# A change to a kernel

A Trainium2 kernel in Tile. Each change is traced through the code before it is run; then its result is given, and at the end why.

## The inputs

From the reference program:

~~~python
D_MODEL = 1024
BATCH = 1
SEQ = 512
DEPTH = 1
N_BRANCH = 3
POOL_WINDOWS = (2, 4, 8, 16)
POOL_WIDTH = D_MODEL // 2
POOL_GROUP = POOL_WIDTH // len(POOL_WINDOWS)
CONV_WIDTH = D_MODEL // 2
CONV_K = 3
HEAD_DIM = 64
ATTN_GROUPS = ((128, 1), (512, 4), (2048, 16))
HEADS_PER_GROUP = 4
N_HEADS = HEADS_PER_GROUP * len(ATTN_GROUPS)
ATTN_WIDTH = N_HEADS * HEAD_DIM
ATTN_OUT = HEADS_PER_GROUP * HEAD_DIM
ATTN_BLOCK = 128
D_FF = 4 * D_MODEL
EPS = 1e-6
MASK_VALUE = -1e30
OFF_POOL = 0
OFF_CONV_B = OFF_POOL + POOL_WIDTH
OFF_CONV_C = OFF_CONV_B + CONV_WIDTH
OFF_CONV_X = OFF_CONV_C + CONV_WIDTH
OFF_Q = OFF_CONV_X + CONV_WIDTH
OFF_K = OFF_Q + ATTN_WIDTH
OFF_V = OFF_K + ATTN_WIDTH
OFF_GATE = OFF_V + ATTN_WIDTH
IN_COLS = OFF_GATE + N_BRANCH * D_MODEL
kernel_name = "hybrid_pool_conv_dilated_attn_block"
_drawn_inputs = setup_inputs
def setup_inputs(seed: int = 0) -> dict:
    key = jax.random.key(seed)
    ks = jax.random.split(key, 17)
    L, D = DEPTH, D_MODEL
    def nrm(k, shape, fan_in):
        return jax.random.normal(k, shape, jnp.float32) * (fan_in ** -0.5)
    def gain(k, shape):
        return 1.0 + 0.02 * jax.random.normal(k, shape, jnp.float32)
    return {
        "x": jax.random.normal(ks[0], (BATCH, SEQ, D), jnp.float32),
        "norm_mix": gain(ks[1], (L, D)),
        "w_in": nrm(ks[2], (L, D, IN_COLS), D),
        "b_gate": 0.01 * jax.random.normal(ks[3], (L, N_BRANCH * D), jnp.float32),
        "pool_mix": nrm(ks[4], (L, len(POOL_WINDOWS), POOL_GROUP, POOL_GROUP), POOL_GROUP),
        "pool_scale": gain(ks[5], (L, POOL_WIDTH)),
        "conv_w": nrm(ks[6], (L, CONV_K, CONV_WIDTH), CONV_K),
        "q_gain": gain(ks[7], (L, HEAD_DIM)),
        "k_gain": gain(ks[8], (L, HEAD_DIM)),
        "w_pool_up": nrm(ks[9], (L, POOL_WIDTH, D), POOL_WIDTH),
        "w_conv_out": nrm(ks[10], (L, CONV_WIDTH, D), CONV_WIDTH),
        "w_attn_up": nrm(ks[11], (L, ATTN_OUT, D), ATTN_OUT),
        "w_o": nrm(ks[12], (L, D, D), D),
        "norm_mlp": gain(ks[13], (L, D)),
        "w_ff1": nrm(ks[14], (L, D, D_FF), D),
        "w_ff2": nrm(ks[15], (L, D_FF, D), D_FF),
    }
def setup_inputs(seed=0):
    import zlib
    import numpy as np
    out = dict(_drawn_inputs(seed))
    spreads = {}
    factors = {'norm_mix': 2.752,
     'b_gate': 21.853,
     'pool_scale': 28.255,
     'q_gain': 30.061,
     'k_gain': 30.652,
     'norm_mlp': 12.317}
    for name, (base, spread) in spreads.items():
        noise = np.random.default_rng([zlib.crc32(name.encode()), seed]).standard_normal(out[name].shape)
        drawn = base * np.exp(spread * noise) if base else spread * noise
        out[name] = __import__('jax').numpy.asarray(drawn.astype(out[name].dtype))
    for name, factor in factors.items():
        out[name] = (out[name] * factor).astype(out[name].dtype)
    return out
~~~

## The kernel

This version passes the check below.

~~~python
from collections import deque
from contextlib import ExitStack
import numpy as np
import concourse.bass as bass
import concourse.bass_isa as bass_isa
import concourse.tile as tile
from concourse import mybir
from concourse._compat import with_exitstack
F32 = mybir.dt.float32
F32R = mybir.dt.float32r
BF16 = mybir.dt.bfloat16
AF = mybir.ActivationFunctionType
OP = mybir.AluOpType
PSUM = bass.MemoryType.PSUM
P = 128
D = 1024
S = 512
KC = D // P
EPS = 1e-6
NEG = -1e30
HD = 64
WINDOWS = (2, 4, 8, 16)
OFF_POOL = 0
OFF_B = 512
OFF_C = 1024
OFF_X = 1536
OFF_Q = 2048
OFF_K = OFF_Q + 768
OFF_V = OFF_K + 768
OFF_G = OFF_V + 768
NFF = 32
AHEAD = 1
FORMS_AHEAD = 2
WARM = 9
STEPS = 2
LONG = (38, 57)
V_NM, V_NF, V_BG, V_PS, V_CW, V_QG, V_KG = 0, 8, 16, 40, 44, 56, 57
NV = 58
C_M0, C_M1, C_M2, C_ID, C_BD, C_IC = 0, 256, 384, 512, 640, 768
NCONST = C_IC + 4 * 16
def z_order():
    def qkv(p):
        return [(n, (g, p), off + (2 * g + p) * P)
                for g in range(3) for n, off in (("q", OFF_Q), ("k", OFF_K), ("v", OFF_V))]
    def conv(i):
        return [(n, i, off + i * P) for n, off in (("cc", OFF_C), ("cx", OFF_X), ("cb", OFF_B))]
    pool = [("pool", g, OFF_POOL + g * P) for g in range(4)]
    z = qkv(0) + conv(0) + conv(1) + qkv(1) + pool + conv(2) + conv(3)
    gates = [[("gate", (n, m), OFF_G + n * D + m * P) for n in range(3)] for m in range(KC)]
    return z, gates
@with_exitstack
def hybrid_layer(ctx: ExitStack, tc: tile.TileContext, xT, wst, pmix, vecs, consts, outT):
    nc = tc.nc
    z, gates = z_order()
    cpool = ctx.enter_context(tc.tile_pool(name="cpool", bufs=1))
    wpool = ctx.enter_context(tc.tile_pool(name="wpool", bufs=3))
    front = ExitStack()
    def right(stack, name, **kw):
        return stack.enter_context(tc.tile_pool(name=name, bufs=1, side="right", **kw))
    zpool = right(front, "zpool")
    apool = right(front, "apool")
    tmps = [apool, 13]
    ps = ctx.enter_context(tc.tile_pool(name="ps", bufs=8, space=PSUM))
    uid = [0]
    def nm(s):
        uid[0] += 1
        return f"{s}_{uid[0]}"
    def bank():
        return ps.tile([P, S], F32, tag="bank", name=nm("bank"))
    def tmp(dt=F32):
        return tmps[0].tile([P, S], dt, tag="tmp", bufs=tmps[1], name=nm("tmp"))
    def act_tile(tag, bufs, dt=F32):
        return apool.tile([P, S], dt, tag=tag, bufs=bufs, name=nm(tag))
    def xs(dt=F32R):
        return act_tile("xs", 16, dt)
    def br(dt=F32R):
        return act_tile("br", 20, dt)
    def mg(dt=F32R):
        return act_tile("mg", 16, dt)
    ahead = deque()
    lp = None
    n_loaded = [0]
    end = [wst.shape[0] - 2 * NFF]
    def raw_unit():
        return wpool.tile([P, 1024], F32, tag="raw", bufs=3, name=nm("raw"))
    def unit():
        while len(ahead) <= AHEAD and n_loaded[0] < end[0]:
            raw = raw_unit()
            nc.sync.dma_start(raw, wst[n_loaded[0]])
            ahead.append(split(raw, lp if n_loaded[0] in LONG else wpool))
            n_loaded[0] += 1
        return ahead.popleft()
    def split(raw, pool):
        hi = pool.tile([P, 1024], F32R, tag="wh", name=nm("wh"))
        lo = pool.tile([P, 1024], F32R, tag="wl", name=nm("wl"))
        nc.scalar.activation(hi, raw, AF.Copy)
        nc.vector.tensor_tensor(lo, raw, hi.bitcast(F32), OP.subtract)
        return hi, lo
    def mm3(out, w, cols, x, start, stop):
        (wh, wl), (xh, xl) = w, x
        nc.tensor.matmul(out, wh[:, cols], xh, start=start, stop=False)
        nc.tensor.matmul(out, wh[:, cols], xl, start=False, stop=False)
        nc.tensor.matmul(out, wl[:, cols], xh, start=False, stop=stop)
    def cols(i):
        return slice(i * P, (i + 1) * P)
    warm = zpool.tile([P, S], BF16, name="warm")
    nc.vector.memset(warm, 0.0)
    wb = bank()
    for _ in range(WARM):
        nc.tensor.matmul(wb, warm[:, :P], warm, start=True, stop=True)
    vec = cpool.tile([P, NV], F32, name="vec")
    nc.scalar.preload_act_table_set("natural_log_exp_and_others")
    raw_x, raw_w = [], []
    for k in range(KC):
        if k % 2 == 0:
            raw_w.append(raw_unit())
        half = slice(512 * (k % 2), 512 * (k % 2) + 512)
        nc.sync.dma_start(raw_w[-1][:, half], wst[k // 2, :, half])
        if k == 0:
            nc.sync.dma_start(vec, vecs)
        t = mg(F32)
        nc.sync.dma_start(t, xT[:, k, :])
        raw_x.append(t)
    n_loaded[0] = KC // 2
    cst = zpool.tile([P, NCONST], F32, name="cst")
    nc.sync.dma_start(cst, consts)
    ident = cst[:, C_ID:C_ID + P]
    ones = cpool.tile([P, P], F32, name="ones")
    nc.vector.memset(ones, 1.0)
    epst = cpool.tile([P, 1], F32, name="epst")
    nc.vector.memset(epst, EPS)
    bd = zpool.tile([P, P], F32R, name="bd")
    def split_gain(raw, gain, on_act):
        hi, lo = xs(), xs()
        if on_act:
            nc.scalar.activation(hi, raw, AF.Copy, scale=gain)
        else:
            nc.vector.tensor_scalar(hi, raw, gain, None, op0=OP.mult)
        nc.vector.scalar_tensor_tensor(lo, raw, gain, hi.bitcast(F32), op0=OP.mult, op1=OP.subtract)
        return hi, lo
    def rsqrt_start(total, n):
        v = tmp()
        nc.scalar.activation(v, total, AF.Identity, scale=1.0 / n, bias=epst)
        y = tmp()
        nc.scalar.activation(y, v, AF.Ln)
        nc.scalar.activation(y, y, AF.Exp, scale=-0.5)
        t = tmp()
        nc.scalar.activation(t, y, AF.Square)
        def newton(out):
            nc.vector.scalar_tensor_tensor(t, t, -0.5, v, op0=OP.mult, op1=OP.mult)
            out = t if out is None else out
            nc.vector.scalar_tensor_tensor(out, t, 1.5, y, op0=OP.add, op1=OP.mult)
            return out
        return newton
    class Rstd:
        def __init__(self):
            self.acc = None
        def add(self, t, eng=None):
            sq = tmp()
            nc.scalar.activation(sq, t, AF.Square)
            if self.acc is None:
                self.acc = sq
            else:
                (eng or nc.gpsimd).tensor_tensor(self.acc, self.acc, sq, OP.add)
        def end(self, name):
            b = bank()
            nc.tensor.matmul(b, ones, self.acc, start=True, stop=True)
            r = (zpool if name == "rstd" else cpool).tile([P, S], F32, name=name)
            return rsqrt_start(b, D)(r)
    first = [bank() for _ in range(4)]
    x = []
    rs1 = Rstd()
    for kk in range(4):
        hi = wpool.tile([P, 1024], F32R, tag="wh", name=nm("wh"))
        lo = wpool.tile([P, 1024], F32R, tag="wl", name=nm("wl"))
        for k2 in range(2):
            k = 2 * kk + k2
            half = slice(512 * k2, 512 * k2 + 512)
            nc.scalar.activation(hi[:, half], raw_w[kk][:, half], AF.Copy)
            x.append(split_gain(raw_x[k], vec[:, V_NM + k:V_NM + k + 1], False))
            tc.keep_in_program_order(nc.vector.tensor_tensor(
                lo[:, half], raw_w[kk][:, half], hi[:, half].bitcast(F32), OP.subtract))
            rs1.add(raw_x[k])
            if k == KC - 1:
                rstd = rs1.end("rstd")
            for i in range(4):
                mm3(first[i], (hi, lo), cols(4 * k2 + i), x[k], k == 0, k == KC - 1)
    nc.scalar.activation(bd, cst[:, C_BD:C_BD + P], AF.Copy)
    def z_matmul(out):
        w = unit()
        for k in range(KC):
            mm3(out, w, cols(k), x[k], k == 0, k == KC - 1)
    side = deque()
    def pump(gens=None):
        for g in list(side) if gens is None else gens:
            if next(g, None) is None:
                side.remove(g)
    def begin(g):
        if next(g, None) is not None:
            side.append(g)
    at = ExitStack()
    atp = right(at, "atp")
    vx = {}
    def perm(ap):
        return ap.rearrange("p (l r) -> p r l", r=4)
    def in_order(ap, g):
        return ap if g == 0 else perm(ap)
    def out_order(ap, g):
        return ap if g == 0 else ap.rearrange("p (r l) -> p r l", r=4)
    def qk_evac(kind, idx, b):
        g, p = idx
        gc = V_QG if kind == "q" else V_KG
        zq = tmp()
        nc.vector.tensor_tensor(zq, b, rstd, OP.mult)
        sq, sqh, sql = tmp(), tmp(F32R), tmp(F32R)
        nc.scalar.activation(sq, zq, AF.Square)
        nc.scalar.activation(sqh, sq, AF.Copy)
        nc.gpsimd.tensor_tensor(sql, sq, sqh.bitcast(F32), OP.subtract)
        for _ in range(STEPS):
            yield 1
        sb = bank()
        nc.tensor.matmul(sb, bd, sqh, start=True, stop=False)
        nc.tensor.matmul(sb, bd, sql, start=False, stop=True)
        newton = rsqrt_start(sb, HD)
        yield 1
        rs = newton(None)
        qn = mg(F32)
        nc.vector.scalar_tensor_tensor(out_order(qn, g), in_order(zq, g), vec[:, gc:gc + 1],
                                       in_order(rs, g), op0=OP.mult, op1=OP.mult)
        qkv[kind, idx] = qn
    def v_evac(kind, idx, b):
        g, p = idx
        vt = tmp()
        nc.vector.tensor_tensor(out_order(vt, g), in_order(b, g), in_order(rstd, g), OP.mult)
        for _ in range(STEPS):
            yield 1
        tb = bank()
        for j in range(4):
            nc.tensor.transpose(tb[:, cols(j)], vt[:, cols(j)], ident)
        v = atp.tile([P, 4, 192], F32, tag=f"vx{g}", bufs=2, name=nm("vx"))
        nc.gpsimd.memset(v[:, :, 64:128], 1.0)
        tv = tb.rearrange("p (j c) -> p j c", j=4)
        nc.scalar.activation(v[:, :, 0:64], tv[:, :, 0:64], AF.Copy)
        nc.vector.tensor_copy(v[:, :, 128:192], tv[:, :, 64:128])
        qkv[kind, idx] = v
        if g == 2:
            begin(attention(p))
    qkv = {}
    def attention(p):
        q = [qkv["q", (g, p)] for g in range(3)]
        k = [qkv["k", (g, p)] for g in range(3)]
        v = [qkv["v", (g, p)] for g in range(3)]
        pv, dn = tmp(), tmp()
        m0 = cst[:, C_M0:C_M0 + 256]
        scores = []
        def pairs(ap):
            return ap.rearrange("p (j c) -> p j c", j=2)
        heads = [slice(0, 64), slice(64, 128)]
        for _ in heads:
            scores.append(tuple(br(F32) for _ in range(4)))
        for half in range(2):
            bs = [bank(), bank()]
            for jj in range(2):
                j = 2 * half + jj
                n = 256 if j < 3 else 128
                for b, hs in zip(bs, heads):
                    nc.tensor.matmul(b[:, jj * 256:jj * 256 + n], k[0][hs, cols(j)],
                                     q[0][hs, j * P:j * P + n], start=True, stop=True)
            for b, sc in zip(bs, scores):
                s = sc[half]
                if half == 0:
                    nc.vector.scalar_tensor_tensor(pairs(s), pairs(b), HD ** -0.5,
                                                   m0.unsqueeze(1).to_broadcast([P, 2, 256]),
                                                   op0=OP.mult, op1=OP.add)
                else:
                    nc.vector.scalar_tensor_tensor(s[:, :256], b[:, :256], HD ** -0.5, m0,
                                                   op0=OP.mult, op1=OP.add)
                    nc.vector.scalar_tensor_tensor(s[:, 256:384], b[:, 256:384], HD ** -0.5, m0[:, :P],
                                                   op0=OP.mult, op1=OP.add)
            yield 1
        for g, mc in ((1, C_M1), (2, C_M2)):
            bs = [bank(), bank()]
            for r in range(4):
                for b, hs in zip(bs, heads):
                    nc.tensor.matmul(b[:, cols(r)], k[g][hs, cols(r)], q[g][hs, cols(r)],
                                     start=True, stop=True)
            for b, sc in zip(bs, scores):
                nc.vector.scalar_tensor_tensor(
                    sc[1 + g].rearrange("p (r l) -> p r l", r=4),
                    b.rearrange("p (r l) -> p r l", r=4), HD ** -0.5,
                    cst[:, mc:mc + P].unsqueeze(1).to_broadcast([P, 4, P]), op0=OP.mult, op1=OP.add)
            yield 1
        for sa, sb, s1, s2 in scores:
            s1r, s2r = (s.rearrange("p (r l) -> p r l", r=4) for s in (s1, s2))
            mx = tmp()
            nc.vector.tensor_tensor(perm(mx), s1r, s2r, OP.max)
            for c, s in ((0, pairs(sa)[:, :, :P]), (256, pairs(sb)[:, :, :P]), (P, pairs(sa)[:, :, P:])):
                m = pairs(mx[:, c:c + 256])
                nc.vector.tensor_tensor(m, m, s, OP.max)
            nc.vector.tensor_tensor(mx[:, 384:], mx[:, 384:], sb[:, P:256], OP.max)
            M = tmp()
            nc.gpsimd.partition_all_reduce(M, mx, P, bass_isa.ReduceOp.max)
            for j in range(4):
                n = 256 if j < 3 else 128
                s = (sa, sb)[j // 2][:, 256 * (j % 2):256 * (j % 2) + n]
                nc.vector.tensor_tensor(s, s, M[:, P * j:P * j + n], OP.subtract)
            nc.scalar.activation(sa, sa, AF.Exp)
            nc.scalar.activation(sb[:, :384], sb[:, :384], AF.Exp)
            for s, sr in ((s1, s1r), (s2, s2r)):
                nc.vector.tensor_tensor(sr, sr, perm(M), OP.subtract)
                nc.scalar.activation(s, s, AF.Exp)
            yield 1
        yield 1
        for h in range(2):
            hs, ds = heads[h], heads[1 - h]
            sa, sb, s1, s2 = scores[h]
            vc = slice(64 * h, 64 * h + P)
            pb = bank()
            for r in range(4):
                nc.tensor.matmul(pb[:, cols(r)], v[1][:, r, vc], s1[:, cols(r)], start=True, stop=False)
                nc.tensor.matmul(pb[:, cols(r)], v[2][:, r, vc], s2[:, cols(r)], start=False, stop=True)
            acc = tmp()
            nc.scalar.activation(perm(acc), pb.rearrange("p (r l) -> p r l", r=4), AF.Copy)
            pa = bank()
            s0 = [(sa, sb)[j // 2][:, 256 * (j % 2):256 * (j % 2) + 256] for j in range(4)]
            for n in range(4):
                if n:
                    nc.tensor.matmul(pa[:, cols(n)], v[0][:, n - 1, vc], s0[n - 1][:, P:],
                                     start=True, stop=False)
                nc.tensor.matmul(pa[:, cols(n)], v[0][:, n, vc], s0[n][:, :P], start=n == 0, stop=True)
            nc.vector.tensor_tensor(pv[hs], acc[hs], pa[hs], OP.add)
            nc.vector.tensor_tensor(dn[hs], acc[ds], pa[ds], OP.add)
            if h == 0:
                yield 1
        r, t = tmp(), tmp()
        nc.scalar.activation(r, dn, AF.Ln)
        nc.scalar.activation(r, r, AF.Exp, scale=-1.0)
        nc.vector.scalar_tensor_tensor(t, dn, -1.0, r, op0=OP.mult, op1=OP.mult)
        nc.vector.scalar_tensor_tensor(r, t, 2.0, r, op0=OP.add, op1=OP.mult)
        nc.vector.tensor_tensor(r, pv, r, OP.mult)
        y_attn[p] = split_tile(r, br)
    def split_tile(t, alloc):
        hi, lo = alloc(), alloc()
        nc.scalar.activation(hi, t, AF.Copy)
        nc.vector.tensor_tensor(lo, t, hi.bitcast(F32), OP.subtract)
        return hi, lo
    cu = [atp.tile([P, S + 2], F32, name=f"cu{i}") for i in range(2)]
    for t in cu:
        nc.vector.memset(t[:, 0:2], 0.0)
    pu = [atp.tile([P, S + 16], F32, name=f"pu{i}") for i in range(3)]
    for t in pu:
        nc.vector.memset(t[:, 0:16], 0.0)
    conv_out, conv_z = {}, {}
    def conv_evac(kind, i, b):
        if kind == "cx":
            u = cu[i % 2]
            t = tmp()
            nc.vector.tensor_tensor(t, b, rstd, OP.mult)
            nc.vector.tensor_tensor(u[:, 2:], conv_z["cc", i], t, OP.mult)
            return
        t = tmp()
        nc.vector.tensor_tensor(t, b, rstd, OP.mult)
        conv_z[kind, i] = t
        if kind == "cb":
            u, y = cu[i % 2], tmp()
            cw = [vec[:, V_CW + 3 * i + j:V_CW + 3 * i + j + 1] for j in range(3)]
            nc.scalar.activation(y, u[:, 2:], AF.Copy, scale=cw[2])
            nc.vector.scalar_tensor_tensor(y, u[:, 0:S], cw[0], y, op0=OP.mult, op1=OP.add)
            nc.vector.scalar_tensor_tensor(y, u[:, 1:S + 1], cw[1], y, op0=OP.mult, op1=OP.add)
            nc.vector.tensor_tensor(y, y, t, OP.mult)
            conv_out[i] = split_tile(y, br)
    pool_out = {}
    mixw = []
    def load_mix():
        raw = raw_unit()
        nc.sync.dma_start(raw[:, :4 * P], pmix)
        hi = zpool.tile([P, 4 * P], F32R, name="mixh")
        lo = zpool.tile([P, 4 * P], F32R, name="mixl")
        nc.scalar.activation(hi, raw[:, :4 * P], AF.Copy)
        nc.vector.tensor_tensor(lo, raw[:, :4 * P], hi.bitcast(F32), OP.subtract)
        mixw.extend((hi, lo))
    def pool_evac(g, b):
        w = WINDOWS[g]
        u = pu[0]
        nc.vector.tensor_tensor(u[:, 16:], b, rstd, OP.mult)
        s, step = u, 1
        while step < w:
            o = pu[1] if s is not pu[1] else pu[2]
            nc.gpsimd.tensor_tensor(o[:, 16:], s[:, 16:], s[:, 16 - step:S + 16 - step], OP.add)
            s, step = o, 2 * step
        d = tmp()
        nc.vector.scalar_tensor_tensor(d[:, w - 1:], s[:, 16 + w - 1:], 1.0 / w, u[:, 16 + w - 1:],
                                       op0=OP.mult, op1=OP.subtract)
        ic = cst[:, C_IC + 16 * g:C_IC + 16 * g + w - 1]
        nc.vector.tensor_tensor(d[:, :w - 1], s[:, 16:16 + w - 1], ic, OP.mult)
        nc.vector.tensor_tensor(d[:, :w - 1], d[:, :w - 1], u[:, 16:16 + w - 1], OP.subtract)
        dx = split_tile(d, lambda: tmp(F32R))
        yield 1
        yield 1
        if w > 4:
            yield 1
        yb = bank()
        mm3(yb, mixw, cols(g), dx, True, True)
        sc = vec[:, V_PS + g:V_PS + g + 1]
        hi, lo = br(), br()
        nc.scalar.activation(hi, yb, AF.Copy, scale=sc)
        nc.vector.scalar_tensor_tensor(lo, yb, sc, hi.bitcast(F32), op0=OP.mult, op1=OP.subtract)
        pool_out[g] = hi, lo
    y_attn = {}
    for i, (kind, idx, _) in enumerate(z):
        if i < 4:
            b = first[i]
        else:
            b = bank()
            z_matmul(b)
        waiting = list(side)
        if kind in "qk":
            begin(qk_evac(kind, idx, b))
        elif kind == "v":
            begin(v_evac(kind, idx, b))
        elif kind == "pool":
            if idx == 0:
                load_mix()
            begin(pool_evac(idx, b))
        else:
            conv_evac(kind, idx, b)
        if i > 4:
            pump(waiting)
    res = []
    merged = []
    wo_banks = [None] * 8
    wo_w = {}
    def wo_mm(half, k, outs):
        if k % 2 == 0:
            wo_w[half] = unit()
        for i in range(4):
            mm3(outs[i], wo_w[half], cols(4 * (k % 2) + i), merged[k], k == 0, k == KC - 1)
    def wo_chunk(m):
        w = unit()
        wo_banks[m] = bank()
        for k in range(KC):
            mm3(wo_banks[m], w, cols(k), merged[k], k == 0, k == KC - 1)
    attn_w = None
    for m in range(KC):
        gt = []
        for n in range(3):
            b = bank()
            z_matmul(b)
            t = tmp()
            nc.vector.tensor_tensor(t, b, rstd, OP.mult)
            c = V_BG + 8 * n + m
            nc.scalar.activation(t, t, AF.Sigmoid, bias=vec[:, c:c + 1])
            gt.append(t)
            pump()
        if m == 0:
            while side:
                pump()
            at.close()
            rp = ctx.enter_context(tc.tile_pool(name="rp", bufs=1))
            lp = right(front, "lp")
            for k in range(KC):
                t = rp.tile([P, S], F32, name=f"res{k}")
                nc.scalar.dma_start(t, xT[:, k, :])
                res.append(t)
        w = unit()
        if m % 4 == 0:
            attn_w = unit()
        ba, bb, bc = bank(), bank(), bank()
        for k in range(4):
            mm3(bb, w, cols(4 + k), conv_out[k], k == 0, k == 3)
        for k in range(2):
            mm3(bc, attn_w, cols(2 * (m % 4) + k), y_attn[k], k == 0, k == 1)
        for k in range(4):
            mm3(ba, w, cols(k), pool_out[k], k == 0, k == 3)
        for t, b in zip(gt, (ba, bb, bc)):
            nc.vector.tensor_tensor(t, t, b, OP.mult)
        nc.vector.tensor_tensor(gt[0], gt[0], gt[1], OP.add)
        nc.vector.tensor_tensor(gt[0], gt[0], gt[2], OP.add)
        merged.append(split_tile(gt[0], mg))
        if m >= 1:
            if m == 1:
                for i in range(4):
                    wo_banks[i] = bank()
            wo_mm(0, m - 1, wo_banks[:4])
    wo_mm(0, KC - 1, wo_banks[:4])
    wo_chunk(4)
    wo_chunk(5)
    wo_chunk(6)
    wo_chunk(7)
    front.close()
    back = ExitStack()
    fpool = right(back, "fpool", reuse_waits="tile")
    sm = ExitStack()
    spool = right(sm, "spool", reuse_waits="tile")
    tmps[:] = [fpool, 6]
    H = S // 2
    def ftile(name):
        return fpool.tile([P, 4, S], F32, tag="f", bufs=8, name=nm(name))
    base = n_loaded[0]
    B11, B12, B22, B21 = range(4)
    def w1_block(g, i):
        return wst[base + 4 * g + i]
    NG = NFF // 4
    def order():
        yield from [("P1", 0), ("P1", 1), ("Q5", 0), ("P2", 0), ("Q3", 0), ("Q6", 0), ("Q5", 1), ("P2", 1),
                    ("Q7", 0), ("Q3", 1), ("Q4", 0)]
        for g in range(2, NG):
            yield from [("P1", g), ("Q6", g - 1), ("Q5", g), ("P2", g), ("Q7", g - 1), ("Q3", g)]
            if g < NG - 1:
                yield ("Q4", g - 1)
        yield from [("Q6", NG - 1), ("Q4", NG - 2), ("Q7", NG - 1), ("Q4", NG - 1)]
    def wx():
        return fpool.tile([P, 1024], F32, tag="wx", bufs=3, name=nm("wx"))
    def wy():
        return fpool.tile([P, 1024], F32, tag="wy", bufs=2, name=nm("wy"))
    def w1_forms():
        xt, yt, bt = {}, {}, {}
        def u(g):
            b12 = raw_unit()
            nc.sync.dma_start(b12, w1_block(g, B12))
            xt[g] = wx()
            nc.vector.tensor_tensor(xt[g], bt[g], b12, OP.add)
        for kind, g in order():
            if kind == "P1":
                bt[g] = raw_unit()
                nc.sync.dma_start(bt[g], w1_block(g, B11))
                yield bt[g]
                u(g)
            elif kind == "Q5":
                yield xt[g]
                nc.gpsimd.dma_start(xt[g], w1_block(g, B22), accum_op=OP.add)
            elif kind == "P2":
                z = raw_unit()
                nc.sync.dma_start(z, w1_block(g, B21))
                yield z
            elif kind == "Q3":
                yt[g] = wy()
                nc.sync.dma_start(yt[g], w1_block(g, B22))
                yield yt[g]
                nc.gpsimd.dma_start(yt[g], w1_block(g, B12), accum_op=OP.add)
            elif kind == "Q6":
                yield xt[g]
                nc.gpsimd.dma_start(xt[g], w1_block(g, B21), accum_op=OP.add)
            elif kind == "Q7":
                yield yt[g]
            elif kind == "Q4":
                yield xt[g]
    forms = w1_forms()
    ready = deque()
    def w_fill(n):
        while len(ready) < n:
            t = next(forms, None)
            if t is None:
                break
            ready.append(split(t, wpool))
    def w_form():
        w_fill(FORMS_AHEAD + 1)
        return ready.popleft()
    rs2 = Rstd()
    hs = [ftile("hs") for _ in range(2)]
    def x2_evac(m):
        nc.vector.tensor_tensor(res[m], res[m], wo_banks[m], OP.add)
        nc.scalar.activation(hs[m // 4][:, m % 4], res[m], AF.Copy, scale=vec[:, V_NF + m:V_NF + m + 1])
    a11, a21 = hs[0][:, :, :H], hs[0][:, :, H:]
    a12, a22 = hs[1][:, :, :H], hs[1][:, :, H:]
    sx = {}
    def diff_tile(name):
        return ftile(name)[:, 0:2].rearrange("p a (b c) -> p (a b) c", c=H)
    def split_form(kind, t, ks):
        if kind not in sx:
            sx[kind] = [spool.tile([P, 4, H], F32R, name=f"{kind}{part}") for part in "hl"]
        hi, lo = (x[:, ks] for x in sx[kind])
        nc.scalar.activation(hi, t[:, ks], AF.Copy)
        nc.vector.tensor_tensor(lo, t[:, ks], hi.bitcast(F32), OP.subtract)
    s1, s2, s4, s3, n22 = (diff_tile(n) for n in ("s1", "s2", "s4", "s3", "n22"))
    def diff(t, a, b, ks):
        nc.vector.tensor_tensor(t[:, ks], a[:, ks], b[:, ks], OP.subtract)
    ALL = slice(0, 4)
    for m in range(4):
        x2_evac(m)
    split_form("P1", a11, ALL)
    w_fill(1)
    x2_evac(4)
    x2_evac(5)
    ks = slice(0, 2)
    diff(s1, a21, a22, ks)
    split_form("Q5", s1, ks)
    split_form("P2", a12, ks)
    diff(s2, a11, s1, ks)
    split_form("Q6", s2, ks)
    for m in range(6):
        rs2.add(res[m], nc.vector)
    x2_evac(6)
    x2_evac(7)
    ks2 = slice(2, 4)
    diff(s1, a21, a22, ks2)
    split_form("Q5", s1, ks2)
    w_fill(2)
    split_form("P2", a12, ks2)
    diff(s2, a11, s1, ks2)
    diff(s4, a12, s2, ALL)
    split_form("Q3", s4, ALL)
    split_form("Q6", s2, ks2)
    for m in range(6, KC):
        rs2.add(res[m], nc.vector)
    def product(kind, out, start, stop):
        (wh, wl), (xh, xl) = w_form(), sx[kind]
        for b in range(2):
            for k in range(4):
                w = cols(4 * b + k)
                first, last = start and b == 0 and k == 0, stop and b == 1 and k == 3
                o = out[:, b * H:(b + 1) * H]
                nc.tensor.matmul(o, wh[:, w], xh[:, k], start=first, stop=False, skip_group_check=True)
                nc.tensor.matmul(o, wh[:, w], xl[:, k], start=False, stop=False, skip_group_check=True)
                nc.tensor.matmul(o, wl[:, w], xh[:, k], start=False, stop=last, skip_group_check=True)
    f = []
    def halves(ap):
        return ap.rearrange("p (b t) -> p b t", b=2)
    def relu_sq(out, c, h):
        r = rstd2[:, h * H:(h + 1) * H].unsqueeze(1).to_broadcast([P, 2, H])
        nc.vector.scalar_tensor_tensor(out, c, 0.0, r, op0=OP.max, op1=OP.mult)
    class Group:
        pass
    rstd2 = None
    r2 = None
    groups = [Group() for _ in range(NG)]
    outs, fs, ws = [], [], []
    EARLY = 5
    for kind, g in order():
        q = groups[g]
        if kind == "P1":
            q.A = bank()
            product(kind, q.A, True, True)
            q.x1 = tmp()
            nc.scalar.activation(q.x1, q.A, AF.Copy)
        elif kind == "P2":
            product(kind, q.A, False, True)
            q.f = ftile("f")
            if g == 0:
                nc.scalar.activation(q.f[:, 0:2, :H], halves(q.A), AF.Copy)
            else:
                relu_sq(q.f[:, 0:2, :H], halves(q.A), 0)
        elif kind == "Q5":
            q.T = bank()
            product(kind, q.T, True, True)
            q.x5 = tmp()
            nc.scalar.activation(q.x5, q.T, AF.Copy)
        elif kind == "Q3":
            product(kind, q.T, False, True)
            if g == 0:
                rstd2 = rs2.end("rstd2")
                r2 = rstd2.unsqueeze(1).to_broadcast([P, 2, S])
                diff(s3, a21, a11, ALL)
                split_form("Q7", s3, ALL)
        elif kind == "Q6":
            q.R = bank()
            product(kind, q.R, True, True)
            q.v = tmp()
            nc.vector.tensor_tensor(q.v, q.R, q.x1, OP.subtract)
            nc.vector.tensor_tensor(q.f[:, 2:4, :H], halves(q.v), halves(q.T), OP.add)
            if g == 0:
                nc.scalar.activation(n22, a22, AF.Copy, scale=-1.0)
                split_form("Q4", n22, ALL)
        elif kind == "Q7":
            product(kind, q.R, False, True)
            q.v = tmp()
            nc.vector.tensor_tensor(q.v, q.R, q.x1, OP.subtract)
            nc.vector.tensor_tensor(q.f[:, 2:4, H:], halves(q.v), halves(q.x5), OP.add)
            nc.vector.scalar_tensor_tensor(q.f[:, 2:4], q.f[:, 2:4], 0.0, r2, op0=OP.max, op1=OP.mult)
            nc.scalar.activation(q.f[:, 2:4], q.f[:, 2:4], AF.Square)
            if g == NG - 1:
                n_loaded[0] = base + NFF
                end[0] = wst.shape[0]
                ws.append(unit())
                both = fpool.tile([P, 1024], F32R, tag="wx", bufs=3, name=nm("f0"))
                fs.append((both[:, :S], both[:, S:]))
                nc.scalar.activation(fs[0][0], groups[0].f[:, 0], AF.Copy)
                nc.vector.tensor_tensor(fs[0][1], groups[0].f[:, 0], fs[0][0].bitcast(F32), OP.subtract)
                for m in range(EARLY):
                    outs.append(bank())
                    mm3(outs[m], ws[0], cols(m), fs[0], True, False)
        elif kind == "Q4":
            product(kind, q.R, False, True)
            c = q.f[:, 0:2, H:]
            nc.vector.tensor_tensor(c, halves(q.x1), halves(q.R), OP.subtract)
            if g == 0:
                nc.vector.scalar_tensor_tensor(q.f[:, 0:2], q.f[:, 0:2], 0.0, r2, op0=OP.max, op1=OP.mult)
            else:
                relu_sq(c, c, 1)
            nc.scalar.activation(q.f[:, 0:2], q.f[:, 0:2], AF.Square)
    f = [groups[k // 4].f[:, k % 4] for k in range(NFF)]
    sm.close()
    opool = right(back, "opool", reuse_waits="tile")
    tmps[:] = [opool, 10]
    while len(outs) < KC:
        outs.append(bank())
    TAIL = 3
    for k in range(NFF):
        if k > 0:
            ws.append(unit())
            fs.append(split_tile(f[k], lambda: tmp(F32R)))
        if k < NFF - TAIL:
            for m in range(EARLY if k == 0 else 0, KC):
                mm3(outs[m], ws[k], cols(m), fs[k], k == 0, False)
    for m in range(KC):
        for k in range(NFF - TAIL, NFF):
            mm3(outs[m], ws[k], cols(m), fs[k], False, k == NFF - 1)
        parts = [slice(0, S)] if m < KC - 1 else [slice(0, S // 2), slice(S // 2, S)]
        for t, eng in zip(parts, (nc.sync, nc.scalar)):
            nc.vector.tensor_tensor(res[m][:, t], res[m][:, t], outs[m][:, t], OP.add)
            eng.dma_start(outT[:, m, t], res[m][:, t])
    back.close()
def _chunk(w, c):
    return w[:, c:c + P].reshape(KC, P, P).transpose(1, 0, 2).reshape(P, KC * P)
def _stream(w_in, w_pool_up, w_conv_out, w_attn_up, w_o, w_ff1, w_ff2):
    z, gates = z_order()
    units, long = [], []
    four = np.concatenate([w_in[:, c:c + P] for _, _, c in z[:4]], axis=1).reshape(KC, P, 512)
    for kk in range(4):
        units.append(four[2 * kk:2 * kk + 2].transpose(1, 0, 2).reshape(P, 1024))
    for _, _, c in z[4:]:
        units.append(_chunk(w_in, c))
    def wo(half, kk):
        part = w_o[2 * kk * P:(2 * kk + 2) * P, 512 * half:512 * half + 512]
        return part.reshape(2, P, 512).transpose(1, 0, 2).reshape(P, 1024)
    up = np.concatenate([w_pool_up, w_conv_out], axis=0)
    for m in range(KC):
        for _, _, c in gates[m]:
            units.append(_chunk(w_in, c))
        units.append(_chunk(up, m * P))
        if m % 4 == 0:
            a = w_attn_up[:, m * P:m * P + 512].reshape(2, P, 4, P)
            long.append(len(units))
            units.append(a.transpose(1, 2, 0, 3).reshape(P, 1024))
        if m >= 1 and (m - 1) % 2 == 0:
            units.append(wo(0, (m - 1) // 2))
    for m in range(4, KC):
        units.append(_chunk(w_o, m * P))
    for g in range(NFF // 4):
        blocks = w_ff1[:, 512 * g:512 * g + 512].reshape(2, 4, P, 2, 2, P)
        for kh, ch in ((0, 0), (0, 1), (1, 1), (1, 0)):
            units.append(blocks[kh, :, :, ch].transpose(1, 2, 0, 3).reshape(P, 1024))
    for k in range(NFF):
        units.append(w_ff2[k * P:(k + 1) * P])
    assert tuple(long) == LONG
    return np.ascontiguousarray(np.stack(units))
def _consts():
    c = np.zeros((P, NCONST), np.float32)
    k = np.arange(P)[:, None]
    rel = np.arange(256)[None, :] - k
    c[:, C_M0:C_M0 + 256] = np.where((rel >= 0) & (rel <= 128), 0.0, NEG)
    rel = rel[:, :P]
    c[:, C_M1:C_M1 + P] = np.where(rel >= 0, 0.0, NEG)
    c[:, C_M2:C_M2 + P] = np.where((rel >= 0) & (rel % 4 == 0), 0.0, NEG)
    c[:, C_ID:C_ID + P] = np.eye(P)
    c[:, C_BD:C_BD + P] = np.kron(np.eye(2), np.ones((HD, HD)))
    for g in range(4):
        c[:, C_IC + 16 * g:C_IC + 16 * g + 16] = 1.0 / np.arange(1, 17, dtype=np.float32)
    return c
def kernel(**inputs):
    import concourse.bacc as bacc
    from concourse.bass_utils import run_bass_kernel_spmd
    a = {k: np.asarray(v) for k, v in inputs.items()}
    a = {k: v if k == "x" else v[0] for k, v in a.items()}
    def per_partition(v):
        return v.reshape(-1, P).T
    vecs = np.concatenate([
        per_partition(a["norm_mix"]), per_partition(a["norm_mlp"]), per_partition(a["b_gate"]),
        per_partition(a["pool_scale"]),
        a["conv_w"].reshape(3, 4, P).transpose(2, 1, 0).reshape(P, 12),
        np.tile(a["q_gain"], 2)[:, None], np.tile(a["k_gain"], 2)[:, None],
    ], axis=1)
    arrays = {
        "xT": a["x"][0].T.reshape(KC, P, S).transpose(1, 0, 2),
        "wst": _stream(a["w_in"], a["w_pool_up"], a["w_conv_out"], a["w_attn_up"], a["w_o"],
                       a["w_ff1"], a["w_ff2"]),
        "pmix": a["pool_mix"].transpose(1, 0, 2).reshape(P, 4 * P),
        "vecs": vecs,
        "consts": _consts(),
    }
    arrays = {k: np.ascontiguousarray(v) for k, v in arrays.items()}
    nc = bacc.Bacc("TRN2", target_bir_lowering=False, num_devices=1)
    args = [nc.dram_tensor(n, v.shape, mybir.dt.from_np(v.dtype), kind="ExternalInput").ap()
            for n, v in arrays.items()]
    args.append(nc.dram_tensor("outT", (P, KC, S), F32, kind="ExternalOutput").ap())
    with tile.TileContext(nc) as tc:
        hybrid_layer(tc, *args)
    r = run_bass_kernel_spmd(nc, [arrays], core_ids=[0])
    got = r.results[0]["outT"]
    return np.ascontiguousarray(got.transpose(2, 1, 0)).reshape(1, S, D)
~~~

## The check

Each version is built for the chip and then run in the instruction-level simulator with its race detector on. The run must end, and the outputs must be finite and agree with the reference within bounds. A version can fail by a data race, a semaphore race, a deadlock, NaN or inf, wrong values, a read of memory that it has not written, or a refusal by the build. The simulator fills memory that was never written with NaN and refuses most reads of bytes that still belong to an earlier tile. Tile gives a tile its slot at its first write; tiles of one tag take their slots in the order in which the code first writes them, while other ready work may be reordered; a deadlock over slots is found when the kernel is built.

## Change 1, to the kernel above

~~~diff
--- before.py
+++ after.py
@@ -138,13 +138,11 @@
             nc.vector.tensor_scalar(hi, raw, gain, None, op0=OP.mult)
         nc.vector.scalar_tensor_tensor(lo, raw, gain, hi.bitcast(F32), op0=OP.mult, op1=OP.subtract)
         return hi, lo
-    def rsqrt_start(total, n):
-        v = tmp()
+    def rsqrt_start(total, n, tiles=None):
+        v, y, t = tiles or (tmp(), tmp(), tmp())
         nc.scalar.activation(v, total, AF.Identity, scale=1.0 / n, bias=epst)
-        y = tmp()
         nc.scalar.activation(y, v, AF.Ln)
         nc.scalar.activation(y, y, AF.Exp, scale=-0.5)
-        t = tmp()
         nc.scalar.activation(t, y, AF.Square)
         def newton(out):
             nc.vector.scalar_tensor_tensor(t, t, -0.5, v, op0=OP.mult, op1=OP.mult)
@@ -162,11 +160,13 @@
                 self.acc = sq
             else:
                 (eng or nc.gpsimd).tensor_tensor(self.acc, self.acc, sq, OP.add)
-        def end(self, name):
+        def start(self, tiles=None):
             b = bank()
             nc.tensor.matmul(b, ones, self.acc, start=True, stop=True)
-            r = (zpool if name == "rstd" else cpool).tile([P, S], F32, name=name)
-            return rsqrt_start(b, D)(r)
+            return rsqrt_start(b, D, tiles)
+        def end(self, name):
+            newton = self.start()
+            return newton(zpool.tile([P, S], F32, name=name))
     first = [bank() for _ in range(4)]
     x = []
     rs1 = Rstd()
@@ -564,45 +564,61 @@
     a11, a21 = hs[0][:, :, :H], hs[0][:, :, H:]
     a12, a22 = hs[1][:, :, :H], hs[1][:, :, H:]
     sx = {}
+    spare = ftile("spare")
     def diff_tile(name):
         return ftile(name)[:, 0:2].rearrange("p a (b c) -> p (a b) c", c=H)
-    def split_form(kind, t, ks):
+    def split_form(kind, t, ks, sign=1.0):
         if kind not in sx:
             sx[kind] = [spool.tile([P, 4, H], F32R, name=f"{kind}{part}") for part in "hl"]
         hi, lo = (x[:, ks] for x in sx[kind])
-        nc.scalar.activation(hi, t[:, ks], AF.Copy)
-        nc.vector.tensor_tensor(lo, t[:, ks], hi.bitcast(F32), OP.subtract)
-    s1, s2, s4, s3, n22 = (diff_tile(n) for n in ("s1", "s2", "s4", "s3", "n22"))
+        nc.scalar.activation(hi, t[:, ks], AF.Copy, scale=sign)
+        if sign == 1.0:
+            nc.vector.tensor_tensor(lo, t[:, ks], hi.bitcast(F32), OP.subtract)
+        else:
+            nc.vector.scalar_tensor_tensor(lo, t[:, ks], sign, hi.bitcast(F32), op0=OP.mult, op1=OP.subtract)
+    s1, s2, s4, s3 = (diff_tile(n) for n in ("s1", "s2", "s4", "s3"))
     def diff(t, a, b, ks):
         nc.vector.tensor_tensor(t[:, ks], a[:, ks], b[:, ks], OP.subtract)
-    ALL = slice(0, 4)
-    for m in range(4):
+    ALL, LOW, HIGH = slice(0, 4), slice(0, 2), slice(2, 4)
+    nc.scalar.preload_act_table_set("natural_log_exp_and_others")
+    ordered = ExitStack()
+    ordered.enter_context(tc.manual_schedule(engines={mybir.EngineType.DVE, mybir.EngineType.Activation}))
+    for m in range(5):
         x2_evac(m)
     split_form("P1", a11, ALL)
+    x2_evac(5)
     w_fill(1)
-    x2_evac(4)
-    x2_evac(5)
-    ks = slice(0, 2)
-    diff(s1, a21, a22, ks)
-    split_form("Q5", s1, ks)
-    split_form("P2", a12, ks)
-    diff(s2, a11, s1, ks)
-    split_form("Q6", s2, ks)
+    diff(s1, a21, a22, LOW)
+    split_form("Q5", s1, LOW)
+    split_form("P2", a12, LOW)
+    diff(s2, a11, s1, LOW)
+    split_form("Q6", s2, LOW)
     for m in range(6):
         rs2.add(res[m], nc.vector)
     x2_evac(6)
+    w_fill(2)
     x2_evac(7)
-    ks2 = slice(2, 4)
-    diff(s1, a21, a22, ks2)
-    split_form("Q5", s1, ks2)
-    w_fill(2)
-    split_form("P2", a12, ks2)
-    diff(s2, a11, s1, ks2)
-    diff(s4, a12, s2, ALL)
-    split_form("Q3", s4, ALL)
-    split_form("Q6", s2, ks2)
-    for m in range(6, KC):
-        rs2.add(res[m], nc.vector)
+    diff(s1, a21, a22, HIGH)
+    split_form("Q5", s1, HIGH)
+    def late(kind, g):
+        if (kind, g) == ("P1", 0):
+            split_form("P2", a12, HIGH)
+        elif (kind, g) == ("P1", 1):
+            diff(s2, a11, s1, HIGH)
+            diff(s4, a12, s2, ALL)
+            split_form("Q3", s4, ALL)
+        elif (kind, g) == ("Q5", 0):
+            split_form("Q6", s2, HIGH)
+            for m in range(6, KC):
+                rs2.add(res[m], nc.vector)
+        elif (kind, g) == ("P2", 0):
+            diff(s3, a21, a11, ALL)
+        elif (kind, g) == ("Q6", 0):
+            split_form("Q7", s3, ALL)
+        elif (kind, g) == ("P2", 1):
+            split_form("Q4", a22, ALL, -1.0)
+        elif (kind, g) == ("Q4", 0):
+            ordered.close()
     def product(kind, out, start, stop):
         (wh, wl), (xh, xl) = w_form(), sx[kind]
         for b in range(2):
@@ -645,22 +661,19 @@
             product(kind, q.T, True, True)
             q.x5 = tmp()
             nc.scalar.activation(q.x5, q.T, AF.Copy)
+            if g == 1:
+                rstd2 = newton2(cpool.tile([P, S], F32, name="rstd2"))
+                r2 = rstd2.unsqueeze(1).to_broadcast([P, 2, S])
         elif kind == "Q3":
             product(kind, q.T, False, True)
             if g == 0:
-                rstd2 = rs2.end("rstd2")
-                r2 = rstd2.unsqueeze(1).to_broadcast([P, 2, S])
-                diff(s3, a21, a11, ALL)
-                split_form("Q7", s3, ALL)
+                newton2 = rs2.start([spare[:, i] for i in range(3)])
         elif kind == "Q6":
             q.R = bank()
             product(kind, q.R, True, True)
             q.v = tmp()
             nc.vector.tensor_tensor(q.v, q.R, q.x1, OP.subtract)
             nc.vector.tensor_tensor(q.f[:, 2:4, :H], halves(q.v), halves(q.T), OP.add)
-            if g == 0:
-                nc.scalar.activation(n22, a22, AF.Copy, scale=-1.0)
-                split_form("Q4", n22, ALL)
         elif kind == "Q7":
             product(kind, q.R, False, True)
             q.v = tmp()
@@ -688,6 +701,7 @@
             else:
                 relu_sq(c, c, 1)
             nc.scalar.activation(q.f[:, 0:2], q.f[:, 0:2], AF.Square)
+        late(kind, g)
     f = [groups[k // 4].f[:, k % 4] for k in range(NFF)]
     sm.close()
     opool = right(back, "opool", reuse_waits="tile")
~~~

### Trace

**Step 1. The diff by hunk.**
- `rsqrt_start` takes optional `tiles`; otherwise it calls `tmp()` three times up front.
- `Rstd.end` is split. `start(tiles)` does the bank, the matmul and the ACT part; `end` adds newton into a `zpool` tile.
- `spare = ftile("spare")` is added and `n22` is dropped (tag `f`, 8 slots). `split_form` gains `sign`.
- A table preload is added. `tc.manual_schedule` is opened for DVE and Activation and closed by `late("Q4", 0)`.
- The x2, `w_fill` and split sequence is reordered, with parts moved to `late(kind, g)`.
- At Q5 g=1, newton2 writes `rstd2` in `cpool`. At Q3 g=0, `rs2.start` uses three rows of `spare`. The s3/Q7 and Q4 splits leave their old places.

**Step 2. `rsqrt_start` without tiles.** `tiles or (tmp(), tmp(), tmp())` creates v, y, t. Slots come at first write, and the writes are still v (Identity), y (Ln), t (Square). The order of tag `tmp` is therefore unchanged for qk_evac and for rs1. `rs1.end("rstd")` now creates its tile after the ACT part, but it is written only by newton's last line. All later uses of `rstd` follow that in the code. Nothing moved here.

**Step 3. With tiles.** `[spare[:, i] for i in range(3)]` is a non-empty list of [128, 512] views of a [128, 4, 512] tile. Row 0 = v, row 1 = y, row 2 = t, and row 3 is never touched. The first access of each row is a write: v from bank b, y from v, t from y. Newton reads t and v, then t and y. No unwritten bytes are read, and the three rows are disjoint.

**Step 4. Is every `sx` form complete before its product?** The order is P1,0; P1,1; Q5,0; P2,0; Q3,0; Q6,0; Q5,1; P2,1; Q7,0; Q3,1; Q4,0. `late` runs after each body.
- P1: `split_form("P1", a11, ALL)` follows x2_evac 0..4, so hs[0] rows 0..3 are written.
- Q5: LOW follows evac 5 and HIGH follows evac 7, both before the loop.
- P2: LOW is before the loop and HIGH is in late(P1,0). The first product is P2,0.
- Q3: s2 HIGH and then s4 ALL in late(P1,1). s2 LOW was written earlier, so s4 reads whole rows. The first product is Q3,0.
- Q6: LOW is before the loop and HIGH is in late(Q5,0). The first product is Q6,0.
- Q7: s3 in late(P2,0), split in late(Q6,0). The first product is Q7,0.
- Q4: late(P2,1). The first product is Q4,0, two entries later.

Each form is defined in time, and the key exists in `sx` before `sx[kind]` is looked up.

**Step 5. Is the Q4 sign right?** hi = round(-a22); lo = a22·(-1) - hi. The sum is -a22, as through n22 before. The DVE instruction has one scalar immediate, SBUF inputs and an F32R output, the form `split_gain` uses. All start at partition 0, so the Trainium skill's VectorE warning on inputs in different quadrants does not arise.

**Step 6. When are rstd2 and r2 first read?** newton2 is bound at Q3,0 and called at Q5,1. P2,0 uses a plain Copy. The first readers are `relu_sq` at P2,1 and `r2` at Q7,0 and Q4,0, all after Q5,1. The sum is also complete: m 0..5 are added before the loop, 6 and 7 in late(Q5,0), and the matmul over `self.acc` comes at Q3,0. All eight terms are in.

**Step 7. Can tag `f` starve, now that ACT and DVE are held to code order?** First writes: hs0, hs1, s1, s2, s4 (late P1,1), f0 (P2,0), s3 (late P2,0), spare (Q3,0). That makes eight. The ninth, f1, is at P2,1. By then s1 and s4 were last read in late(P1,1), s2 in late(Q5,0), hs0 by diff s3, s3 by the Q7 split, and spare by newton at Q5,1. hs1 is still needed by the Q4 split directly after f1, but other slots are free. Middle trip: f2 at P2,2 has hs1 free as well. Last: f7 at P2,7 needs the eighth slot beside f0..f6, and all seven helper tiles are dead. No later reader blocks a write.

**Step 8. Tag `tmp`, 6 slots.** Before the loop: acc (sq0), sq1..sq5 = 6, each of sq1..sq5 freed by its DVE add. P1,0 takes x1_0, P1,1 x1_1, Q5,0 x5_0. late(Q5,0) takes sq6 and sq7: acc + 3 + 2 = 6, exactly full. The next is v at Q6,0. sq6 and sq7 are freed by adds earlier in the code, and acc by the matmul at Q3,0. Q5,1 takes x5_1, giving x1_0, x1_1, x5_0, x5_1, v = 5 at most, and v dies at once. At Q7,0 the second v fits. For g=2, x1_0 and x5_0 are dead. It does not jam, and rsqrt adds nothing because it lives in spare.

**Step 9. Weight slots, tags `wh`/`wl`, 3 each.** w_fill(1), w_fill(2), then product 0 fills to three: forms 0, 1, 2. Product 1 splits form 3, which needs form 0 released by product 0's matmuls. These need only sx P1 and a bank. ACT waits on PE there, and PE waits on nothing later on ACT. Raw tag, 3 slots: bt0, b12_0, bt1, then b12_1 takes bt0's slot after the add into xt[0], which is a DVE operation from w_fill(2) and earlier in code. wx: xt[0], xt[1], xt[2] fill three. xt[3] needs xt[0], whose Q4,0 split came earlier. wy: yt[2] needs yt[0], read for Q7,0 earlier. All waits point backwards.

**Step 10. PSUM banks.** wo_banks fill all eight. Each is read by x2_evac before product 0 in code, so A0 finds a released bank. Then A1, T0, b, R0, T1 make six. A0 dies at P2,0, b at the Identity, T0 at Q6,0, R0 at Q4,0. The Copy of A into x1 against P2's accumulation, and T's Copy against Q3's, are same-bank pairs between two engines. Tile's per-tile tracking orders these, and the change leaves them untouched. Only the first matmul of each new bank has start; P2 and Q3 add on.

**Step 11. Accumulating DMAs.** `nc.gpsimd.dma_start(xt[g], ..., accum_op=OP.add)` follows the split that reads xt[g] and precedes the next split. The Trainium skill's DMA page warns that an accumulate beside another access of the same bytes loses data. The generator order is unchanged, and each access is a tracked tile access with its own wait.

**Step 12. The preload and the ordered region.** The preloaded set holds ln and exp; Copy, Square and Identity were used under this set at the front. If the preload moved among the earlier Sigmoids, the Trainium skill's ScalarE page says the back end puts a load before each activation that needs one. How `tc.manual_schedule` treats operations outside it is not printed. By the data order, everything before it can finish without it.

**Step 13. Space.** `f` stays at 8 slots, spool at 7 × 2 tiles, and rstd2 stays in cpool. No growth.

**Step 14. Weighing.** No fault was found. The riskiest new access is the three `spare` rows shared by rsqrt and newton across Q3,0 to Q5,1. It is closed by the f count of eight before f1 and by the newton2 call preceding P2,1. The remaining doubt is the unseen builder behaviour of `manual_schedule`. The forecast is a pass.

Verdict before the run: it passes the check (chance of passing: 84 in 100).

### Result

The version passed the check.

## Why change 1 passed

A near version deadlocked:

~~~text
DeadlockException: Deadlock detected!
Tile wy_719_4083 (needed by I-4084, InstDMACopy from kernel.py::540) is waiting for a slot of tag 'wy' of pool 'fpool' (bufs=2); all of that tag's slots are held by wy_668_3665, wy_692_3849.
Tile tmp_687_3807 (needed by I-3808, InstTensorTensor from kernel.py::674) is waiting for a slot of tag 'tmp' of pool 'fpool' (bufs=6); all of that tag's slots are held by tmp_661_3620, tmp_666_3656, tmp_671_3695, tmp_680_3768, tmp_681_3770, tmp_682_3773.
Tile raw_726_4149 (needed by I-4150, InstDMACopy from kernel.py::528) is waiting for a slot of tag 'raw' of pool 'wpool' (bufs=3); all of that tag's slots are held by raw_699_3919, raw_702_3949, raw_711_4019.
[cut]
~~~

From that version to this one (the hunks that bear on the fault; one other is left out):

~~~diff
--- before.py
+++ after.py
@@ -139,11 +139,9 @@
         nc.vector.scalar_tensor_tensor(lo, raw, gain, hi.bitcast(F32), op0=OP.mult, op1=OP.subtract)
         return hi, lo
-    def rsqrt_start(total, n):
-        v = tmp()
+    def rsqrt_start(total, n, tiles=None):
+        v, y, t = tiles or (tmp(), tmp(), tmp())
         nc.scalar.activation(v, total, AF.Identity, scale=1.0 / n, bias=epst)
-        y = tmp()
         nc.scalar.activation(y, v, AF.Ln)
         nc.scalar.activation(y, y, AF.Exp, scale=-0.5)
-        t = tmp()
         nc.scalar.activation(t, y, AF.Square)
         def newton(out):
@@ -163,8 +161,8 @@
             else:
                 (eng or nc.gpsimd).tensor_tensor(self.acc, self.acc, sq, OP.add)
-        def start(self):
+        def start(self, tiles=None):
             b = bank()
             nc.tensor.matmul(b, ones, self.acc, start=True, stop=True)
-            return rsqrt_start(b, D)
+            return rsqrt_start(b, D, tiles)
         def end(self, name):
             newton = self.start()
@@ -567,13 +565,17 @@
     a12, a22 = hs[1][:, :, :H], hs[1][:, :, H:]
     sx = {}
+    spare = ftile("spare")
     def diff_tile(name):
         return ftile(name)[:, 0:2].rearrange("p a (b c) -> p (a b) c", c=H)
-    def split_form(kind, t, ks):
+    def split_form(kind, t, ks, sign=1.0):
         if kind not in sx:
             sx[kind] = [spool.tile([P, 4, H], F32R, name=f"{kind}{part}") for part in "hl"]
         hi, lo = (x[:, ks] for x in sx[kind])
-        nc.scalar.activation(hi, t[:, ks], AF.Copy)
-        nc.vector.tensor_tensor(lo, t[:, ks], hi.bitcast(F32), OP.subtract)
-    s1, s2, s4, s3, n22 = (diff_tile(n) for n in ("s1", "s2", "s4", "s3", "n22"))
+        nc.scalar.activation(hi, t[:, ks], AF.Copy, scale=sign)
+        if sign == 1.0:
+            nc.vector.tensor_tensor(lo, t[:, ks], hi.bitcast(F32), OP.subtract)
+        else:
+            nc.vector.scalar_tensor_tensor(lo, t[:, ks], sign, hi.bitcast(F32), op0=OP.mult, op1=OP.subtract)
+    s1, s2, s4, s3 = (diff_tile(n) for n in ("s1", "s2", "s4", "s3"))
     def diff(t, a, b, ks):
         nc.vector.tensor_tensor(t[:, ks], a[:, ks], b[:, ks], OP.subtract)
@@ -667,5 +668,5 @@
             product(kind, q.T, False, True)
             if g == 0:
-                newton2 = rs2.start()
+                newton2 = rs2.start([spare[:, i] for i in range(3)])
         elif kind == "Q6":
             q.R = bank()
~~~

The place most easily broken is tag `tmp` (6 slots) between Q3,0 and Q5,1. The rsqrt's v, y, t must live until `newton2` runs at Q5,1, and DVE is held to code order there. At Q3,0 the group tiles x1_0, x1_1 and x5_0 are live too.

In the near version `newton2 = rs2.start()` drew v, y, t from `tmp`: 3 + 3 = 6. Q6,0's `q.v = tmp()` is then a seventh. Its `tensor_tensor` precedes newton on DVE, while x5_0 is released only at Q7,0 and x1_0 at Q4,0. The message shows this: tmp_687, needed by an InstTensorTensor, waits while six tiles hold all the slots. They are likely x1_0, x1_1, x5_0, v, y, t in that order. The `wy` and `raw` waits are likely weight streaming blocked behind it.

`newton2 = rs2.start([spare[:, i] for i in range(3)])` moves the three to tag `f`, so `q.v` is the fourth live `tmp`. `spare` is the eighth first write of `f`, and newton reads it for the last time at Q5,1, before P2,1 writes f1. The deciding rule comes from the stated slot rule and the message: a tile can be written only when a slot of its tag is free, and a holder whose last use stands later in the held order never frees it.

The trace in hindsight. The forecast was right. Step 8 decided it, ending with rsqrt "adds nothing because it lives in spare"; step 7 did the matching count for `f`, with eight first writes before f1. Step 4 is false in one place: it puts Q4,0 "two entries later" than P2,1, but the order is P2,1, Q7,0, Q3,1, Q4,0, so it is three; the form is still complete in time. Step 5 is loose in calling the form with a scalar immediate the one `split_gain` uses: there the scalar is `gain`, a [P, 1] operand, while `split_form` passes the immediate `sign`; the sign result is unaffected. Step 12 rested on unprinted behaviour of `manual_schedule`. The pass settles that it builds and runs here in the simulator; it settles nothing about the chip, which was not run.

To carry over. When a change splits a computation so its temporaries live across later steps, and engines are held to code order, count the tag's live tiles at each first write in between, including the short-lived ones. If the temporaries move to another tag, repeat the count there.
